# A change to a kernel

A Trainium2 kernel in raw Bass. Each change is traced through the code before it is run; then its result is given, and at the end why.

## The inputs

From the reference program:

~~~python
D_MODEL = 1024
BATCH = 1
SEQ = 256
DEPTH = 2
GRID_W = 64
CTX_LEN = 256
N_EVEN = (DEPTH + 1) // 2
N_ODD = DEPTH // 2
N_MOD = 6
NORM_EPS = 1e-6
ROPE_BASE = 10000.0
Q_BLOCK = 128
NEG_INF = -1e30
A_GROUPS = 4
A_GROUP_DIM = 128
A_WIDTH = A_GROUPS * A_GROUP_DIM
CHUNK = 128
B_HEADS = 4
B_HEAD_DIM = 64
B_WIDTH = B_HEADS * 2 * B_HEAD_DIM
EVEN_IN = 2 * A_WIDTH + 3 * B_WIDTH
C_HEADS = 8
C_HEAD_DIM = 64
C_WIDTH = C_HEADS * C_HEAD_DIM
WIN_H = 8
WIN_W = 16
D_HEADS = 4
D_NOPE = 64
D_ROPE = 32
D_VDIM = 128
Q_LORA = 256
KV_LORA = 128
D_WIDTH = D_HEADS * D_VDIM
ODD_IN = 3 * C_WIDTH + Q_LORA + KV_LORA + D_ROPE
MIX_WIDTH = A_WIDTH + B_WIDTH
D_FF = 2816
N_EXPERTS = 8
TOP_K = 2
D_FF_EXPERT = 3584
kernel_name = 'hybrid_diffusion_trunk'
~~~

The reference program's inputs, by name, type and shape:

~~~text
x: float32 [1, 256, 1024]
c: float32 [1, 1024]
ctx: float32 [1, 256, 1024]
c_ctx: float32 [1024]
w_mod: float32 [2, 1024, 6144]
b_mod: float32 [2, 6144]
norm_g: float32 [2, 4, 1024]
ev_w_in: float32 [1, 1024, 2560]
ev_w_out: float32 [1, 1024, 1024]
sgu_w: float32 [1, 4, 128, 128]
sgu_b: float32 [1, 4, 128]
sgu_g: float32 [1, 512]
diff_lq1: float32 [1, 64]
diff_lk1: float32 [1, 64]
diff_lq2: float32 [1, 64]
diff_lk2: float32 [1, 64]
diff_subln_g: float32 [1, 128]
ffn_w1: float32 [1, 1024, 2816]
ffn_w3: float32 [1, 1024, 2816]
ffn_w2: float32 [1, 2816, 1024]
od_w_in: float32 [1, 1024, 1952]
od_w_out: float32 [1, 1024, 1024]
na_rpb: float32 [1, 8, 15, 31]
mla_gq: float32 [1, 256]
mla_w_uq: float32 [1, 256, 384]
mla_gkv: float32 [1, 128]
mla_w_ukv: float32 [1, 128, 768]
router_w: float32 [1, 1024, 8]
moe_w1: float32 [1, 8, 1024, 3584]
moe_w3: float32 [1, 8, 1024, 3584]
moe_w2: float32 [1, 8, 3584, 1024]
~~~

## The kernel

This version passes the check below. Parts that the changes do not touch are left out, as marked.

~~~python
import math
import numpy as np
import concourse.bass as bass
from concourse import mybir
from contextlib import ExitStack
F32 = mybir.dt.float32
F32R = mybir.dt.float32r
I32 = mybir.dt.int32
U32 = mybir.dt.uint32
ALU = mybir.AluOpType
ACT = mybir.ActivationFunctionType
AX = mybir.AxisListType.X
P = 128
D = 1024
KT = D // P
CTX = 256
TOK = 512
SEQ = 256
TT = TOK // P
EPS = 1e-6
GRID = 64
WIN_W = 16
RPB_W = 31
ROWS = SEQ // GRID
REPEAT = GRID + 1
A_W = 512
EV_IN = 2560
OD_IN = 1952
FF = 2816
FT = FF // P
NE = 8
FFE = 3584
JE = FFE // 512
UNIT = 2048
NRAW = 6
NSPLIT = 2
NSP_E = 3
CAP = 128
LAM_INIT = 0.8 - 0.6 * math.exp(-0.3 * 0)
C_ID, C_ONE, C_R0, C_R1, C_TRI, C_IOTA, C_MASK, C_NEG = 0, 128, 256, 384, 480, 608, 736, 800
C_SEL = 864
C_ALL = 896
V_NG, V_C, V_GQ, V_GKV, V_SUB, V_SG, V_ALL = 0, 64, 80, 82, 83, 84, 88
# ... lines 44 to 64 left out
    def angles(dim):
        n = dim // 4
        inv = (1.0 / (np.float32(10000.0) ** (np.arange(n, dtype=np.float32) / np.float32(n)))).astype(np.float32)
        row, col = (t // GRID).astype(np.float32), (t % GRID).astype(np.float32)
        return np.concatenate([row[:, None] * inv, col[:, None] * inv], axis=-1).astype(np.float32)
# ... lines 70 to 77 left out
    def cols(m, c0, n=256):
        return [(0, (KT, n), m.rearrange("(k p) n -> p k n", p=P)[:, :, c0:c0 + n])]
    def mods(l, m0, m1):
        return [("split", f"mod{l}", cols(w["w_mod"][l], 256 * m)) for m in range(m0, m1)]
# ... lines 82 to 90 left out
    down = w["ffn_w2"][0].rearrange("(k p) n -> p k n", p=P)
    units += [("split", "down", [(0, (2, D), down[:, 2 * s:2 * s + 2, :])]) for s in range(FT // 2)]
    od = w["od_w_in"][0]
# ... lines 94 to 101 left out
NORMS = ["n0", "sub0", "sub1", "sub2", "sub3", "n1", "n2", "n3", "n4", "cq", "ckv", "n5", "n6", "n7"]
def expert_order():
    order = [("a", 0), ("b", 0)]
    for j in range(1, JE):
        order += [("a", j), ("b", j), ("d", j - 1)]
    return order + [("d", JE - 1)]
ORDER = expert_order()
NU = 2 * len(ORDER)
XBANK = (7, 2)
CBANK = (6, 7, 2, 3)
def trunk(nc, w, out):
    ctx = ExitStack()
    with ctx:
        def sb(name, shape, dt=F32):
            return ctx.enter_context(nc.sbuf_tensor(name, shape, dt))
        sems = {}
        def S(name):
            if name not in sems:
                sems[name] = ctx.enter_context(nc.semaphore(name))
            return sems[name]
        RAW = sb("raw_weights", [P, NRAW, UNIT])
        SPH = sb("split_high", [P, NSPLIT, UNIT], F32R)
        SPL = sb("split_low", [P, NSPLIT, UNIT], F32R)
        X = sb("residual", [P, KT, TOK])
        HH = sb("h_high", [P, KT, TOK], F32R)
        HL = sb("h_low", [P, KT, TOK], F32R)
        Y = sb("y", [P, KT, TOK])
        CON = sb("constants", [P, C_ALL])
        TAB = sb("angles", [P, 4, SEQ])
        IDR = sb("ident_r", [P, P], F32R)
        BM = sb("b_mod_cols", [P, 96])
        VC = sb("vector_cols", [P, V_ALL])
        SC = sb("silu_c", [P, KT, 2])
        SCR = sb("silu_c_halves", [P, 4 * KT + P], F32R)
        MROW = sb("mod_row_buffers", [36, 512])
        MT = sb("mod_tiles", [64, 2, P])
        MOD = sb("modulation", [P, 2, 48, 2])
        VEC = sb("affine", [P, 2, 4, KT, 2])
        SM = sb("small", [P, 64])
        OVS = ExitStack()
        OV = OVS.enter_context(nc.sbuf_tensor("overlay", [P, 12288], F32))
        OVS.close()
        MP = sb("expert_onehot", [P, 2, NE + 1, CAP], F32R)
        MPT = sb("expert_onehot_t", [P, NE + 1, SEQ], F32R)
        XEH, XEL = sb("xe_high", [P, KT, CAP], F32R), sb("xe_low", [P, KT, CAP], F32R)
        GTH, GTL = sb("gt_high", [P, 2, 512], F32R), sb("gt_low", [P, 2, 512], F32R)
        YEH, YEL = sb("ye_high", [P, D], F32R), sb("ye_low", [P, D], F32R)
        PS = [ctx.enter_context(nc.psum_tensor(f"bank{i}", [P, 512], F32)) for i in range(8)]
        ident, ones = CON[:, C_ID:C_ID + P], CON[:, C_ONE:C_ONE + P]
        tri = CON[:, C_TRI:C_TRI + P]
        def ov(a, n, *shape):
            v = OV[:, a:a + n]
            if len(shape) == 2:
                return v.rearrange("p (a b) -> p a b", a=shape[0])
            return v
        SQ, TMP, HF, RS = ov(0, 1024, 2, 512), ov(1024, 1024, 2, 512), ov(2048, 1024, 2, 512), ov(3072, 512)
        QK, V, U = ov(0, 4096, 8, 512), ov(4096, 2048, 4, 512), ov(6144, 2048, 4, 512)
        SV, OUN = ov(8192, 2048, 4, 512), ov(10240, 2048, 4, 512)
        WST, SBB = Y[:, 7, :], Y[:, 6, :]
        PB = Y[:, 0:4, :]
        PT = Y[:, 4:6, :]
        QC, KC, VCT = ov(0, 1024, 4, 256), ov(1024, 2048, 4, 512), ov(3072, 2048, 4, 512)
        CQ, CKV = ov(5120, 512, 2, 256), ov(5632, 512)
        KD, VD, QD = ov(6144, 2048, 4, 512), ov(8192, 2048, 4, 512), ov(10240, 1024, 4, 256)
        BT = ov(11264, 512, 2, 256)
        G = ov(0, FT * 512, FT, 512)
        HFULL = Y[:, :, 256:512]
        YACC = Y[:, :, 0:256]
        HTH = HH[:, 0:4, :].rearrange("p (t f) n -> p t (f n)", t=2)
        HTL = HL[:, 0:4, :].rearrange("p (t f) n -> p t (f n)", t=2)
        YG, GE, SIL = X[:, 0:4, 0:256], X[:, 4:6, 0:256], X[:, 6:8, 0:256]
        RT = ov(10752, 512)
        OUTT = ov(4096, 2048, 2, 1024)
        UNITS = weight_units(w)
        need, count = [], [0] * NRAW
        release, ns, nd = [], 0, 0
        split_at, direct_at = [], []
        of = {}
        full_after = []
        for r, (kind, stage, parts) in enumerate(UNITS):
            count[r % NRAW] += 16 * len(parts)
            need.append(count[r % NRAW])
            if kind == "split":
                of.setdefault(stage, []).append(ns)
                full_after.append((full_after[-1] if ns else 0)
                                  + (0 if stage == "down" else 1 if stage[:3] == "mod" else 2))
                ns += 1
                split_at.append(r)
                release.append(("split_low_done", ns))
            elif kind == "latent":
                latent_at = r
                release.append(("mla_full", 12))
            else:
                nd += 1
                direct_at.append(r)
                release.append(("direct_used", nd))
        stage_of = [UNITS[r][1] for r in split_at]
        def run(stage):
            s, last, out_, i = of[stage][0], of[stage][-1], [], 0
            while s <= last or (s < ns and stage_of[s][:3] == "mod"):
                mod = stage_of[s][:3] == "mod"
                out_.append((s, None if mod else i))
                i += not mod
                s += 1
            return out_
        mod_index = {s: i for i, s in enumerate(of["mod0"] + of["mod1"])}
        def raw_of(r):
            return RAW[:, r % NRAW, :]
        def esplit(u):
            g = u % NSP_E
            if g < NSPLIT:
                return SPH[:, g, :], SPL[:, g, :]
            return (HH[:, 4:8, :].rearrange("p a b -> p (a b)"), HL[:, 4:8, :].rearrange("p a b -> p (a b)"))
        def item_used(b, e, i):
            return S("e_slots"), e * NU + (b * NE * NU + NSP_E + 2 * i + 2)
        def halves(c0):
            return [(0, 0, 256), (1, 256, 512)] if c0 == 0 else [(1, 0, 256)]
        def norm(name, nt, src, width, dim, ready, scratch=(SQ, RS)):
            return dict(name=name, nt=nt, src=src, width=width, dim=dim, ready=ready, sq=scratch[0], rs=scratch[1])
        def xs(c0):
            return lambda t: X[:, t, c0:TOK]
        def ys(c0):
            return lambda t: Y[:, t, c0:TOK]
        N = {
# ... lines 226 to 245 left out
        def norm_root(name):
            return S("norm_root"), N[name]["index"] + 1
        def act_square(act, n, t):
            act.wait_ge(S(n["ready"][0]), n["ready"][1](t))
            if t >= 2:
                act.wait_ge(S("squares_used"), n["tiles_before"] + t - 1)
            act.activation(n["sq"][:, t % 2, :n["width"]], n["src"](t), ACT.Square).then_inc(S("squares"), 1)
        def act_squares(act, n):
            for t in range(n["nt"]):
                act_square(act, n, t)
        def act_root(act, n):
            act.wait_ge(S("squares_used"), n["tiles_before"] + n["nt"])
            act.activation(n["rs"][:, :n["width"]], PS[6][:, :n["width"]], ACT.Sqrt,
                           bias=SM[:, 0:1], scale=1.0 / n["dim"]).then_inc(S("norm_root"), 1)
        def pe_sum(pe, n, t):
            pe.wait_ge(S("squares"), n["tiles_before"] + t + 1)
            pe.matmul(PS[6][:, :n["width"]], ones, n["sq"][:, t % 2, :n["width"]],
                      start=(t == 0), stop=(t == n["nt"] - 1)).then_inc(S("squares_used"), 1)
        def pe_sums(pe, n):
            for t in range(n["nt"]):
                pe_sum(pe, n, t)
        own_steps = [0]
        def link(dve, ins):
            own_steps[0] += 1
            ins.then_inc(S("vector_step"), 1)
            dve.wait_ge(S("vector_step"), own_steps[0])
        def dve_rstd(dve, n):
            dve.wait_ge(*norm_root(n["name"]))
            r = n["rs"][:, :n["width"]]
            link(dve, dve.reciprocal(r, r))
        def mod_vectors(l, which):
            return VEC[:, l, 2 * which], MOD[:, l, 24 * which:24 * which + 8]
        def dve_modulate(dve, n, c0, full=False):
            nt, wd = n["nt"], n["width"]
            def tmp(t):
                if t >= 2:
                    dve.wait_ge(S(n["name"] + "_h"), t - 1)
                dve.tensor_tensor(TMP[:, t % 2, :wd], n["src"](t), RS[:, :wd], ALU.mult)\
                   .then_inc(S(n["name"] + "_tmp"), 1)
            tmp(0)
            tmp(1)
            for t in range(nt):
                if not full:
                    dve.wait_ge(S(n["name"] + "_hh"), t + 1)
                    dve.tensor_tensor(HL[:, t, c0:TOK], HF[:, t % 2, :wd], HH[:, t, c0:TOK].bitcast(F32),
                                      ALU.subtract).then_inc(S(n["name"] + "_hl"), 1)
                if t + 2 < nt:
                    tmp(t + 2)
        def act_modulate(act, n, l, which, c0, full=False):
# ... lines 295 to 311 left out
            def tmp(t):
                dve.tensor_tensor(TMP[:, t % 2, :wd], n["src"](t), RS[:, :wd], ALU.mult)\
                   .then_inc(S(n["name"] + "_tmp"), 1)
# ... lines 315 to 323 left out
                    last = dve.scalar_tensor_tensor(xt, TMP[:, t % 2, a0:a1], gg[:, t, v:v + 1], xt,
                                                    ALU.mult, ALU.add)
                last.then_inc(S(n["name"] + "_res"), 1)
        def act_split(act, s):
            r = split_at[s]
            act.wait_ge(S(f"raw{r % NRAW}"), need[r])
            if s >= NSPLIT:
                act.wait_ge(*unit_used(s - NSPLIT))
            act.activation(SPH[:, s % NSPLIT, :], raw_of(r), ACT.Copy).then_inc(S("split_high_done"), 1)
        def dve_split(dve, s):
            dve.wait_ge(S("split_high_done"), s + 1)
            dve.tensor_tensor(SPL[:, s % NSPLIT, :], raw_of(split_at[s]), SPH[:, s % NSPLIT, :].bitcast(F32),
                              ALU.subtract).then_inc(S("split_low_done"), 1)
        def upto(eng, one):
            at = [0]
            def to(s):
                while at[0] <= min(s, ns - 1):
                    one(eng, at[0])
                    at[0] += 1
            return to
        def three(pe, ps, wh, wl, xh, xl, first, last):
            pe.matmul(ps, wh, xh, start=first, stop=False)
            pe.matmul(ps, wh, xl, start=False, stop=False)
            return pe.matmul(ps, wl, xh, start=False, stop=last)
        def bank_full(s, j):
            return S("bank_full"), full_after[s] - 1 + j
        def unit_used(s):
            if s in of["down"]:
                return S("gk_used"), 2 * of["down"].index(s) + 2
            return S("bank_full"), full_after[s]
        def gemm_unit(pe, s, kind, c0, banks, free, hready=None, offs=(0, 128)):
            hi, lo = SPH[:, s % NSPLIT, :], SPL[:, s % NSPLIT, :]
            pe.wait_ge(S("split_low_done"), s + 1)
            for j in range(2):
                if free[j] is not None:
                    pe.wait_ge(*free[j])
                parts = 1 if kind == "f" else 2
                for q in range(parts):
                    for k in range(KT):
                        if hready is not None and j == 0 and q == 0:
                            pe.wait_ge(S(hready), k + 1)
                        if kind == "f":
                            a = slice(256 * k + offs[j], 256 * k + offs[j] + P)
                            m = three(pe, banks[j][:, :TOK - c0], hi[:, a], lo[:, a], HH[:, k, c0:TOK],
                                      HL[:, k, c0:TOK], k == 0, k == KT - 1)
                        else:
                            tt = 2 * j + q
                            a, b = slice(P * tt, P * tt + P), slice(256 * k, 256 * k + 256)
                            m = three(pe, banks[j][:, 256 * q:256 * q + 256], HH[:, k, a], HL[:, k, a],
                                      hi[:, b], lo[:, b], k == 0, k == KT - 1)
                if j == 0:
                    m.then_inc(S("bank_full"), 1)
            m.then_inc(S("bank_full"), 1)
        def pe_mod(pe, s):
            i = mod_index[s]
            if i % 2 == 0 and i >= 2:
                pe.wait_ge(S("mod_rows"), i // 2)
            pe.wait_ge(S("split_low_done"), s + 1)
            o = PS[7][:, 256 * (i % 2):256 * (i % 2) + 256]
            for k in range(KT):
                for half in (SPH, SPL):
                    last = pe.matmul(o, SCR[:, 4 * k:4 * k + P], half[:, s % NSPLIT, 256 * k:256 * k + 256],
                                     start=(k == 0 and half is SPH), stop=(k == KT - 1 and half is SPL))
            last.then_inc(S("bank_full"), 1)
        def act_mod(act, s):
            i = mod_index[s]
            if i % 2 == 0:
                return
            n = i // 2
            act.wait_ge(*unit_used(s))
            if n >= 6:
                act.wait_ge(S(f"mod_moved{n % 2}"), 64 * ((n - 4) // 2))
# ... lines 396 to 398 left out
            if n < 4:
                move_rows(act, n, f"first_moved{n % 2}")
        def move_rows(eng, n, moved):
            eng.wait_ge(S("mod_rows"), n + 1)
            if n >= 8 and n % 4 == 0:
                eng.wait_ge(S("mod_full"), n // 4 - 1)
            for r in range(4):
                eng.dma_start(MT[16 * r + 4 * (n % 4):16 * r + 4 * (n % 4) + 4, (n // 4) % 2, :],
                               MROW[32 * (n % 2) + r:32 * (n % 2) + r + 1, :].rearrange("r (m c) -> r m c", m=4))\
                    .then_inc(S(moved), 16)
        def pe_mod_third(pe, t):
            for b in range(2):
                if t == 0:
                    pe.wait_ge(S(f"first_moved{b}"), 64 * 2)
                else:
                    pe.wait_ge(S(f"mod_moved{b}"), 64 * 2 * t)
            pe.matmul(PS[6][:, 0:32], MT[0:64, t % 2, :], CON[0:64, C_SEL:C_SEL + 32],
                      start=True, stop=True).then_inc(S("mod_full"), 1)
        def dve_mod_third(dve, t):
            l, m0 = t // 3, 16 * (t % 3)
            dve.wait_ge(S("mod_full"), t + 1)
            dve.tensor_tensor(MOD[:, l, m0:m0 + 16, :], PS[6][:, 0:32].rearrange("p (m v) -> p m v", v=2),
                              BM[:, 48 * l + m0:48 * l + m0 + 16].rearrange("p (m o) -> p m o", o=1)
                              .to_broadcast([P, 16, 2]), ALU.add).then_inc(S("mod_evac"), 1)
            dve.wait_ge(S("mod_evac"), t + 1)
        def dve_affine(dve, l, which, plus_one, m):
            g = VC[:, V_NG + 8 * (4 * l + which):V_NG + 8 * (4 * l + which) + 8]\
                .rearrange("p (m o) -> p m o", o=1).to_broadcast([P, KT, 2])
            return dve.scalar_tensor_tensor(VEC[:, l, which], MOD[:, l, m:m + 8, :], plus_one, g, ALU.add, ALU.mult)
# ... lines 428 to 450 left out
        NB_ = len(att1) - 8
        def pe_attention(pe, a, units):
            def scores(i):
                u = units[i]
                if i >= 2:
                    pe.wait_ge(S(f"exp{a}"), i - 1)
                for m in range(len(u["q"])):
                    last = pe.matmul(PS[2 * (i % 2) + m][:, :P * u["nk"]], u["q"][m], u["k"][m],
                                     start=True, stop=True)
                last.then_inc(S(f"scores{a}"), 1)
# ... lines 461 to 564 left out
        def pe_sgu(pe, g):
            if g >= 2:
                pe.wait_ge(S("sgu_mixed"), g - 1)
            for t in range(TT):
                last = pe.matmul(PS[2 + g % 2][:, P * t:P * t + P], SV[:, t, P * g:P * g + P], WST[:, P * g:P * g + P],
                                 start=True, stop=True)
            last.then_inc(S("sgu_full"), 1)
        def dve_sgu(dve, g):
            t1 = Y[:, 4 + g % 2, :]
            dve.wait_ge(S("sgu_full"), g + 1)
            if g >= 2:
                dve.wait_ge(S("sgu_out"), g - 1)
            bias = SBB[:, P * g:P * g + P].rearrange("p (o n) -> p o n", o=1).to_broadcast([P, TT, P])
            dve.scalar_tensor_tensor(t1.rearrange("p (t n) -> p t n", t=TT),
                                     PS[2 + g % 2][:, :].rearrange("p (t n) -> p t n", t=TT),
                                     VC[:, V_SG + g:V_SG + g + 1], bias, ALU.mult, ALU.add)\
               .then_inc(S("sgu_mixed"), 1)
            dve.wait_ge(S("sgu_mixed"), g + 1)
            dve.tensor_tensor(U[:, g, :], t1, U[:, g, :], ALU.mult).then_inc(S("sgu_out"), 1)
        def ropes(l):
            if l == 0:
                return [(QK[:, t, CTX:TOK], CON[:, C_R0:C_R0 + P], TAB[:, 0, :], TAB[:, 1, :]) for t in range(8)]
            r, c, s = CON[0:96, C_R1:C_R1 + 96], TAB[0:96, 2, :], TAB[0:96, 3, :]
            return [(QD[0:96, h, :], r, c, s) for h in range(4)] + [(KD[0:96, h, CTX:TOK], r, c, s) for h in range(4)]
        def pe_rope(pe, l, ready, tiles=range(8)):
            for i in tiles:
                x, r, c, s = ropes(l)[i]
                pe.wait_ge(*ready(i))
                if i >= 2:
                    pe.wait_ge(S(f"rot_sin{l}"), i - 1)
                pe.matmul(PS[4 + i % 2][0:x.shape[0], :SEQ], r, x, start=True, stop=True).then_inc(S(f"rot{l}"), 1)
        def dve_rope(dve, l, tiles=range(8)):
            for i in tiles:
                x, r, c, s = ropes(l)[i]
                n = x.shape[0]
                t1, t2 = Y[0:n, i % 2, 0:256], Y[0:n, i % 2, 256:512]
                dve.wait_ge(S(f"rot{l}"), i + 1)
                if i >= 2:
                    dve.wait_ge(S(f"roped{l}"), i - 1)
                dve.tensor_tensor(t1, PS[4 + i % 2][0:n, :SEQ], s, ALU.mult).then_inc(S(f"rot_sin{l}"), 1)
                link(dve, dve.tensor_tensor(t2, x, c, ALU.mult))
                dve.wait_ge(S(f"rot_sin{l}"), i + 1)
                dve.tensor_tensor(x, t1, t2, ALU.add).then_inc(S(f"roped{l}"), 1)
        block = ctx.enter_context(nc.Block())
        @block.sync
        def _(sp):
# ... lines 611 to 624 left out
            def load(r):
                for off, shape, src in UNITS[r][2]:
                    n = int(np.prod(shape))
                    dst = raw_of(r)[:, off:off + n]
                    if len(shape) == 2:
                        dst = dst.rearrange("p (k n) -> p k n", k=shape[0])
                    sp.dma_start(dst, src).then_inc(S(f"raw{r % NRAW}"), 16)
            def expert_load(b, e, u):
                kind, j = ORDER[u // 2]
                i = u % 2
                if kind == "d":
                    src = w["moe_w2"][0][e].rearrange("(k p) n -> p k n", p=P)[:, 4 * j + 2 * i:4 * j + 2 * i + 2, :]
                    dst = RAW[:, u % NRAW, :].rearrange("p (k n) -> p k n", k=2)
                else:
                    m = w["moe_w1" if kind == "a" else "moe_w3"][0][e].rearrange("(k p) n -> p k n", p=P)
                    src = m[:, 4 * i:4 * i + 4, 512 * j:512 * j + 512]
                    dst = RAW[:, u % NRAW, :].rearrange("p (k n) -> p k n", k=4)
                sp.dma_start(dst, src).then_inc(S(f"eraw{u % NRAW}"), 16)
            def experts(b):
                g0 = b * NE * NU
                for u in range(NRAW):
# ... lines 646 to 648 left out
                    else:
                        sp.wait_ge(S("e_low"), g0 - NRAW + u + 1)
                    expert_load(b, 0, u)
                with sp.Fori(0, NE - 1) as e:
# ... lines 653 to 707 left out
        def _(act):
# ... lines 709 to 729 left out
            for g, s in run("ev"):
# ... lines 731 to 734 left out
                for j in range(2):
                    act.wait_ge(*bank_full(g, j))
                    b = PS[j]
                    if s < 2:
# ... lines 739 to 746 left out
                        dst = V[:, 2 * j:2 * j + 2, 256 * (s - 8):256 * (s - 7)]
                        act.activation(dst, b[:, :].rearrange("p (t n) -> p t n", t=2), ACT.Copy)\
                           .then_inc(S("ev_evac"), 1)
                if s == 4:
                    act.wait_ge(S("sgu_var"), 1)
                    act.activation(SM[:, 36:40], SM[:, 32:40].rearrange("p (t c) -> p t c", c=2)[:, :, 1] if False
                                   else SM[:, 28:32], ACT.Sqrt, bias=SM[:, 0:1]).then_inc(S("sgu_std"), 1)
            act.wait_ge(*unit_used(of["ev"][-1]))
            for g in range(4):
                act.wait_ge(S("sgu_out"), g + 1)
# ... lines 757 to 767 left out
            for g, s in run("evo"):
                to(g + 1)
                for j in range(2):
                    act.wait_ge(*bank_full(g, j))
                    act.activation(Y[:, 2 * s + j, :], PS[j][:, :], ACT.Copy).then_inc(S("y_evac0"), 1)
            act_squares(act, N["n1"])
            act_root(act, N["n1"])
            act_squares(act, N["n2"])
            act_root(act, N["n2"])
            act_modulate(act, N["n2"], 0, 1, 0)
            for g, s in run("up"):
# ... lines 779 to 782 left out
                if s % 2 == 0:
                    p = s // 2
                    for j in range(2):
                        act.wait_ge(*bank_full(g, j))
                        if p >= 2:
                            act.wait_ge(S("g_done"), 2 * (p - 2) + j + 1)
                        act.activation(Y[:, 2 * (p % 2) + j, :], PS[(4 * p + j) % 6][:, :], ACT.Silu)\
                           .then_inc(S("silu_done"), 1)
            for k in range(FT):
                act.wait_ge(S("g_done"), k + 1)
                if k == 0:
                    act.wait_ge(*unit_used(of["up"][-1]))
                if k >= 4:
                    act.wait_ge(S("gk_used"), k - 3)
                act.activation(HH[:, k % 4, :], G[:, k, :], ACT.Copy).then_inc(S("gk_high"), 1)
                if k % 2 == 1:
                    to(of["down"][k // 2] + 1)
            act.wait_ge(S("gk_used"), FT)
            for m in range(4):
                act.activation(Y[:, m, :], PS[m][:, :], ACT.Copy).then_inc(S("ffn_evac"), 1)
            act_squares(act, N["n3"])
            act_root(act, N["n3"])
            act_squares(act, N["n4"])
            act_root(act, N["n4"])
            act_modulate(act, N["n4"], 1, 0, 0)
            for g, s in run("od"):
# ... lines 809 to 812 left out
                for j in range(2):
                    act.wait_ge(*bank_full(g, j))
                    b = PS[j]
                    if s < 2:
# ... lines 817 to 828 left out
                        for h in range(4):
                            last = act.activation(KD[64:96, h, :], b[96:128, :], ACT.Copy)
                        last.then_inc(S("od_evac"), 1)
            for n in ("cq", "ckv"):
                act_squares(act, N[n])
                act_root(act, N[n])
            for i in range(12):
# ... lines 836 to 841 left out
                else:
                    act.activation(VD[:, i - 8, :], b[:, :], ACT.Copy).then_inc(S("mla_evac"), 1)
            act.wait_ge(*unit_used(of["odo"][0] - 1))
            act_attention(act, 1, att1)
            for g, s in run("odo"):
                to(g + 1)
                for j in range(2):
                    act.wait_ge(*bank_full(g, j))
                    act.activation(Y[:, 2 * s + j, 256:512], PS[j][:, :SEQ], ACT.Copy).then_inc(S("y_evac1"), 1)
            act_squares(act, N["n5"])
            act_root(act, N["n5"])
            act_squares(act, N["n6"])
            act_root(act, N["n6"])
            act_modulate(act, N["n6"], 1, 1, 256, full=True)
# ... lines 856 to 861 left out
            def experts(b):
# ... lines 863 to 867 left out
                def xe_high(e, r):
                    act.wait_ge(S("xe_full"), e * 2 + (2 * (NE + 1) * b + r + 1))
                    act.activation(XEH[:, 4 * r:4 * r + 4, :], PS[XBANK[r]][:, :].rearrange("p (f n) -> p f n", f=4),
                                   ACT.Copy).then_inc(S("xe_high"), 1)
                def gt_high(e, j):
                    act.wait_ge(S("gt_full"), e * JE + (JE * NE * b + j + 1))
                    act.activation(GTH[:, j % 2, :], PS[6][:, :], ACT.Copy).then_inc(S("gt_high"), 1)
                def ye_high(e):
                    for c in range(2):
                        act.wait_ge(S("yg"), e * 2 + (2 * (NE + 1) * b + c + 1))
                        act.activation(YEH[:, 512 * c:512 * c + 512], YG[:, 2 * c:2 * c + 2, :], ACT.Copy)\
                           .then_inc(S("ye_high"), 1)
                xe_high(0, 0)
                xe_high(0, 1)
                with act.Fori(0, NE) as e:
                    for i, (kind, j) in enumerate(ORDER):
                        for u in (2 * i, 2 * i + 1):
                            act.wait_ge(S(f"eraw{u % NRAW}"), e * (16 * NU // NRAW)
                                        + (16 * (NE * NU // NRAW) * b + 16 * (u // NRAW + 1)))
                            act.wait_ge(S("e_slots"), e * NU + (g0 + u + 1))
                            act.activation(esplit(u)[0], RAW[:, u % NRAW, :], ACT.Copy).then_inc(S("e_high"), 1)
                        if i == 0:
                            ye_high(e)
# ... lines 891 to 915 left out
        def _(dve):
# ... lines 917 to 937 left out
            dve.tensor_tensor(scr[:, :, 2:4], SC[:, :, :], scr[:, :, 0:2].bitcast(F32), ALU.subtract)\
               .then_inc(S("silu_low"), 1)
            to = upto(dve, dve_split)
            for f in range(KT):
                dve.wait_ge(S("x_full"), f + 1)
                dve.tensor_copy(X[:, f, :], PS[f % 2][:, :]).then_inc(S("x_in"), 1)
                to(f)
            to(KT)
            dve.wait_ge(S("direct_used"), 1)
            dve.wait_ge(S("x_in"), KT)
            dve.tensor_copy(WST, PS[2][:, :]).then_inc(S("wst"), 1)
# ... lines 949 to 983 left out
            dve_affine(dve, 0, 3, 0.0, 40).then_inc(S("affine"), 1)
            dve.wait_ge(*unit_used(of["ev"][-1]))
            for g in range(4):
                dve.wait_ge(S("sgu_high"), g + 1)
# ... lines 988 to 1005 left out
            for g, s in run("up"):
                to(g + 1)
                if s is not None and s % 2 == 1:
                    p = s // 2
                    for j in range(2):
                        dve.wait_ge(*bank_full(g, j))
                        dve.wait_ge(S("silu_done"), 2 * p + j + 1)
                        dve.tensor_tensor(G[:, 2 * p + j, :], PS[(4 * p + 2 + j) % 6][:, :],
                                          Y[:, 2 * (p % 2) + j, :], ALU.mult).then_inc(S("g_done"), 1)
                if s == 19:
                    dve_mod_third(dve, 3)
                    dve_affine(dve, 1, 0, 1.0, 8).then_inc(S("affine"), 1)
            dve.wait_ge(S("g_done"), FT)
            for k in range(FT):
                dve.wait_ge(S("gk_high"), k + 1)
                dve.tensor_tensor(HL[:, k % 4, :], G[:, k, :], HH[:, k % 4, :].bitcast(F32), ALU.subtract)\
                   .then_inc(S("gk_low"), 1)
                if k % 2 == 1:
                    to(of["down"][k // 2] + 1)
            dve.wait_ge(S("gk_used"), FT)
            for m in range(4, 8):
                dve.tensor_copy(Y[:, m, :], PS[m][:, :]).then_inc(S("ffn_evac"), 1)
# ... lines 1028 to 1057 left out
            LG, MX = RT[:, 0:16].rearrange("p (t e) -> p t e", t=2), RT[:, 16:32].rearrange("p (t e) -> p t e", t=2)
            IX = RT[:, 32:48].bitcast(U32).rearrange("p (t e) -> p t e", t=2)
            IF = RT[:, 48:64].rearrange("p (t e) -> p t e", t=2)
            EXP, DIF, G1, G2 = RT[:, 64:66], RT[:, 66:68], RT[:, 68:70], RT[:, 70:72]
            SEL = RT[:, 80:96].rearrange("p (t e) -> p t e", t=2)
            GATE = RT[:, 96:112].rearrange("p (t e) -> p t e", t=2)
            T1 = RT[:, 112:128].rearrange("p (t e) -> p t e", t=2)
            T2 = RT[:, 128:144].rearrange("p (t e) -> p t e", t=2)
            POS = RT[:, 144:160].rearrange("p (t e) -> p t e", t=2)
            CNT, GSL = RT[:, 160:168], RT[:, 176:185]
# ... lines 1068 to 1074 left out
            link(dve, last)
            dve.tensor_tensor(DIF, MX[:, :, 1], MX[:, :, 0], ALU.subtract).then_inc(S("top_diff"), 1)
            link(dve, dve.tensor_copy(IF, IX))
            iota8 = CON[:, C_IOTA:C_IOTA + NE]
# ... lines 1079 to 1141 left out
                def gather(e):
                    for r in range(4):
                        dve.wait_ge(S("comb_full"), e * 4 + (4 * (NE + 1) * b + r + 1))
                        acc = YACC[:, 2 * r:2 * r + 2, :]
                        dve.tensor_tensor(acc, PS[CBANK[r]][:, :].rearrange("p (f n) -> p f n", f=2), acc, ALU.add)\
                           .then_inc(S("comb_done"), 1)
                def xe_low(e, r):
                    dve.wait_ge(S("xe_high"), e * 2 + (2 * (NE + 1) * b + r + 1))
                    dve.tensor_tensor(XEL[:, 4 * r:4 * r + 4, :], PS[XBANK[r]][:, :].rearrange("p (f n) -> p f n", f=4),
                                      XEH[:, 4 * r:4 * r + 4, :].bitcast(F32), ALU.subtract)\
                       .then_inc(S("xe_low"), 1)
                def gt_low(e, j):
                    dve.wait_ge(S("gt_high"), e * JE + (JE * NE * b + j + 1))
                    dve.tensor_tensor(GTL[:, j % 2, :], PS[6][:, :], GTH[:, j % 2, :].bitcast(F32), ALU.subtract)\
                       .then_inc(S("gt_low"), 1)
# ... lines 1157 to 1195 left out
        def _(pe):
# ... lines 1197 to 1199 left out
            pe.transpose(PS[1][:, 0:V_ALL], OV[0:V_ALL, P:2 * P], CON[0:V_ALL, C_ID:C_ID + V_ALL])\
              .then_inc(S("cols_full"), 1)
            pe.wait_ge(S("raw0"), need[0])
            for g in range(4):
                last = pe.transpose(PS[2][:, P * g:P * g + P], raw_of(0)[:, P * g:P * g + P], ident)
# ... lines 1205 to 1240 left out
            pe.wait_ge(S("roped0"), 8)
            pe.wait_ge(S("mod_evac"), 3)
            pe_attention(pe, 0, att0)
            for h in range(4):
                if h >= 1:
                    pe.wait_ge(*norm_root(f"sub{h - 1}"))
                pe_sums(pe, N[f"sub{h}"])
            for g, s in run("evo"):
                free = [(S("y_evac0"), 2 * s - 1 + j) if s else None for j in range(2)]
                gemm_unit(pe, g, "f", 0, PS, free, "mix0" if s == 0 else None)
            pe_sums(pe, N["n1"])
            pe.wait_ge(*norm_root("n1"))
            pe_sums(pe, N["n2"])
            for g, s in run("up"):
                if s is None:
# ... lines 1256 to 1264 left out
                gemm_unit(pe, g, "f", 0, [PS[(2 * s + j) % 6] for j in range(2)], free, "n2_hl" if s == 0 else None)
            pe.wait_ge(S("mod_evac"), 4)
            pe.wait_ge(S("g_done"), FT)
            for d in range(FT // 2):
                s = of["down"][d]
                hi, lo = SPH[:, s % NSPLIT, :], SPL[:, s % NSPLIT, :]
                pe.wait_ge(S("split_low_done"), s + 1)
                for r in range(2):
                    k = 2 * d + r
                    pe.wait_ge(S("gk_low"), k + 1)
                    for m in range(8):
                        a = slice(D * r + P * m, D * r + P * m + P)
                        last = three(pe, PS[m][:, :], hi[:, a], lo[:, a], HH[:, k % 4, :], HL[:, k % 4, :],
                                     k == 0, k == FT - 1)
                    last.then_inc(S("gk_used"), 1)
            pe.wait_ge(S("ffn_evac"), 8)
            pe_sums(pe, N["n3"])
            pe.wait_ge(*norm_root("n3"))
            pe_sums(pe, N["n4"])
            for g, s in run("od"):
# ... lines 1285 to 1291 left out
                gemm_unit(pe, g, kind, c0, PS, free, "n4_hl" if s == 0 else None,
                          offs=(96, 128) if s == 7 else (0, 128))
            pe.wait_ge(S("mod_evac"), 5)
            pe_sums(pe, N["cq"])
            pe.wait_ge(*norm_root("cq"))
# ... lines 1297 to 1299 left out
            r = latent_at
            pe.wait_ge(S(f"raw{r % NRAW}"), need[r])
            uq, ukv = raw_of(r)[:, 0:768].rearrange("p (k n) -> p k n", k=2), raw_of(r)[:, 768:1536]
            for i in range(12):
# ... lines 1304 to 1326 left out
            for g, s in run("odo"):
                free = [(S("y_evac1"), 2 * s - 1 + j) if s else None for j in range(2)]
                if s == 0:
                    pe.wait_ge(S("o_evac1"), len(att1))
                gemm_unit(pe, g, "f", 256, PS, free)
            pe.wait_ge(S("mod_evac"), 6)
            pe_sums(pe, N["n5"])
            pe.wait_ge(*norm_root("n5"))
            pe_sums(pe, N["n6"])
            r = direct_at[-1]
            pe.wait_ge(S(f"raw{r % NRAW}"), need[r])
            rw = raw_of(r)[:, 0:64].rearrange("p (k n) -> p k n", k=KT)
            pe.wait_ge(S("n6_h"), KT)
            for t in range(2):
# ... lines 1341 to 1351 left out
            SEL = RT[:, 80:96].rearrange("p (t e) -> p t e", t=2)
            GATE = RT[:, 96:112].rearrange("p (t e) -> p t e", t=2)
# ... lines 1354 to 1361 left out
            def experts(b):
# ... lines 1363 to 1377 left out
                def dispatch(e, r):
                    for f in range(4):
                        n = 0
                        for t in range(2):
                            for half in (HTH, HTL):
                                k = P * (4 * r + f)
                                rhs = MP[:, t, e, :] if isinstance(e, int) else \
                                    MP[:, t, bass.ds(e, 1), :].rearrange("p a n -> p (a n)")
                                last = pe.matmul(PS[XBANK[r]][:, P * f:P * f + P], half[:, t, k:k + P], rhs,
                                                 start=(n == 0), stop=(n == 3))
                                n += 1
                    last.then_inc(S("xe_full"), 1)
# ... lines 1390 to 1409 left out
                def turn(e, j):
                    pe.wait_ge(S("ge_free"), e * JE + (JE * NE * b + j + 2))
                    if j >= 1:
                        pe.wait_ge(S("gt_low"), e * JE + (JE * NE * b + j))
                    g = GE
                    for k in range(4):
                        src = g[:, k // 2, P * (k % 2):P * (k % 2) + P]
                        last = pe.transpose(PS[6][:, P * k:P * k + P], src, ident)
                    last.then_inc(S("gt_full"), 1)
                def down(e, i, j):
                    pe.wait_ge(S("gt_low"), e * JE + (JE * NE * b + j + 1))
                    for q in range(2):
# ... lines 1422 to 1434 left out
                def combine(e):
                    for r in range(4):
                        pe.wait_ge(S("ye_low"), e * 2 + (2 * (NE + 1) * b + r // 2 + 1))
                        for f in range(2):
                            k = P * (2 * r + f)
                            o = PS[CBANK[r]][:, 256 * f:256 * f + 256]
                            rhs = MPT[:, e, :] if isinstance(e, int) else \
                                MPT[:, bass.ds(e, 1), :].rearrange("p a n -> p (a n)")
                            pe.matmul(o, YEH[:, k:k + P], rhs, start=True, stop=False)
                            last = pe.matmul(o, YEL[:, k:k + P], rhs, start=False, stop=True)
                        last.then_inc(S("comb_full"), 1)
                with pe.Fori(0, NE) as e:
                    pe.wait_ge(S("xe_low"), e * 2 + (2 * (NE + 1) * b + 2))
                    for i, (kind, j) in enumerate(ORDER):
# ... lines 1449 to 1460 left out
                        elif j < JE - 1:
                            down(e, i, j).then_inc(S("e_slots"), 1)
                            if j == JE - 2:
                                dispatch(e + 1, 0)
                                turn(e, JE - 1)
                                dispatch(e + 1, 1)
                        else:
                            down(e, i, j).then_inc(S("e_slots"), 1)
                combine(NE)
            pe.sem_inc(S("ge_free"), 1)
# ... lines 1471 to 1481 left out
_INS = ["x", "c", "ctx", "c_ctx", "w_mod", "b_mod", "norm_g", "ev_w_in", "ev_w_out", "sgu_w", "sgu_b", "sgu_g",
# ... lines 1483 to 1485 left out
def kernel(**inputs):
# ... lines 1487 to 1491 left out
    arrays["rpb"] = np.ascontiguousarray(np.tile(used, (1, 1, REPEAT)))
    arrays["consts"], arrays["angles"] = constants()
    w = {}
    for n, a in arrays.items():
        w[n] = nc.dram_tensor(f"in_{n}", a.shape, mybir.dt.from_np(a.dtype), kind="ExternalInput").ap()
    out = nc.dram_tensor("out_0", (1, SEQ, D), F32, kind="ExternalOutput").ap()
# ... lines 1498 to 1501 left out
~~~

## The check

Each version is built for the chip and then run in the instruction-level simulator with its race detector on. The run must end, and the outputs must be finite and agree with the reference within bounds. A version can fail by a data race, a semaphore race, a deadlock, NaN or inf, wrong values, a read of memory that it has not written, or a refusal by the build. The simulator fills memory that was never written with NaN and refuses most reads of bytes that still belong to an earlier tile.

## Change 1, to the kernel above

~~~diff
--- before.py
+++ after.py
@@ -187,7 +187,7 @@
                                   + (0 if stage == "down" else 1 if stage[:3] == "mod" else 2))
                 ns += 1
                 split_at.append(r)
-                release.append(("split_low_done", ns))
+                release.append(("split_low_done", 2 * ns))
             elif kind == "latent":
                 latent_at = r
                 release.append(("mla_full", 12))
@@ -204,6 +204,7 @@
                 i += not mod
                 s += 1
             return out_
+        token_major = [of["ev"][i] for i in (2, 3, 8, 9)] + [of["od"][i] for i in (4, 5)]
         mod_index = {s: i for i, s in enumerate(of["mod0"] + of["mod1"])}
         def raw_of(r):
             return RAW[:, r % NRAW, :]
@@ -264,6 +265,10 @@
         def pe_sums(pe, n):
             for t in range(n["nt"]):
                 pe_sum(pe, n, t)
+        def pe_sum_pair(pe, n, s):
+            if s >= 0:
+                pe_sum(pe, n, 2 * s)
+                pe_sum(pe, n, 2 * s + 1)
         own_steps = [0]
         def link(dve, ins):
             own_steps[0] += 1
@@ -324,21 +329,35 @@
                     last = dve.scalar_tensor_tensor(xt, TMP[:, t % 2, a0:a1], gg[:, t, v:v + 1], xt,
                                                     ALU.mult, ALU.add)
                 last.then_inc(S(n["name"] + "_res"), 1)
-        def act_split(act, s):
+        def half_of(s, j, a):
+            if s in of["down"]:
+                return a[:, D * j:D * j + D]
+            return a.rearrange("p (k n) -> p k n", k=KT)[:, :, P * j:P * j + P]
+        def half_free(s, j):
+            old = s - NSPLIT
+            if s in of["down"] and old in of["down"]:
+                return S("gk_used"), 2 * of["down"].index(old) + j + 1
+            if s in of["down"] or old in of["down"] or old in token_major:
+                return unit_used(old)
+            return bank_full(old, j) if stage_of[old][:3] != "mod" else unit_used(old)
+        def act_split(act, s, j):
             r = split_at[s]
-            act.wait_ge(S(f"raw{r % NRAW}"), need[r])
+            if j == 0:
+                act.wait_ge(S(f"raw{r % NRAW}"), need[r])
             if s >= NSPLIT:
-                act.wait_ge(*unit_used(s - NSPLIT))
-            act.activation(SPH[:, s % NSPLIT, :], raw_of(r), ACT.Copy).then_inc(S("split_high_done"), 1)
-        def dve_split(dve, s):
-            dve.wait_ge(S("split_high_done"), s + 1)
-            dve.tensor_tensor(SPL[:, s % NSPLIT, :], raw_of(split_at[s]), SPH[:, s % NSPLIT, :].bitcast(F32),
-                              ALU.subtract).then_inc(S("split_low_done"), 1)
+                act.wait_ge(*half_free(s, j))
+            act.activation(half_of(s, j, SPH[:, s % NSPLIT, :]), half_of(s, j, raw_of(r)), ACT.Copy)\
+               .then_inc(S("split_high_done"), 1)
+        def dve_split(dve, s, j):
+            dve.wait_ge(S("split_high_done"), 2 * s + j + 1)
+            dve.tensor_tensor(half_of(s, j, SPL[:, s % NSPLIT, :]), half_of(s, j, raw_of(split_at[s])),
+                              half_of(s, j, SPH[:, s % NSPLIT, :]).bitcast(F32), ALU.subtract)\
+               .then_inc(S("split_low_done"), 1)
         def upto(eng, one):
             at = [0]
-            def to(s):
-                while at[0] <= min(s, ns - 1):
-                    one(eng, at[0])
+            def to(s, j=1):
+                while at[0] <= min(2 * s + j, 2 * ns - 1):
+                    one(eng, at[0] // 2, at[0] % 2)
                     at[0] += 1
             return to
         def three(pe, ps, wh, wl, xh, xl, first, last):
@@ -353,8 +372,8 @@
             return S("bank_full"), full_after[s]
         def gemm_unit(pe, s, kind, c0, banks, free, hready=None, offs=(0, 128)):
             hi, lo = SPH[:, s % NSPLIT, :], SPL[:, s % NSPLIT, :]
-            pe.wait_ge(S("split_low_done"), s + 1)
             for j in range(2):
+                pe.wait_ge(S("split_low_done"), 2 * s + (1 if kind == "f" and j == 0 else 2))
                 if free[j] is not None:
                     pe.wait_ge(*free[j])
                 parts = 1 if kind == "f" else 2
@@ -378,7 +397,7 @@
             i = mod_index[s]
             if i % 2 == 0 and i >= 2:
                 pe.wait_ge(S("mod_rows"), i // 2)
-            pe.wait_ge(S("split_low_done"), s + 1)
+            pe.wait_ge(S("split_low_done"), 2 * s + 2)
             o = PS[7][:, 256 * (i % 2):256 * (i % 2) + 256]
             for k in range(KT):
                 for half in (SPH, SPL):
@@ -747,6 +766,7 @@
                         dst = V[:, 2 * j:2 * j + 2, 256 * (s - 8):256 * (s - 7)]
                         act.activation(dst, b[:, :].rearrange("p (t n) -> p t n", t=2), ACT.Copy)\
                            .then_inc(S("ev_evac"), 1)
+                    to(g + 2, j)
                 if s == 4:
                     act.wait_ge(S("sgu_var"), 1)
                     act.activation(SM[:, 36:40], SM[:, 32:40].rearrange("p (t c) -> p t c", c=2)[:, :, 1] if False
@@ -770,7 +790,9 @@
                 for j in range(2):
                     act.wait_ge(*bank_full(g, j))
                     act.activation(Y[:, 2 * s + j, :], PS[j][:, :], ACT.Copy).then_inc(S("y_evac0"), 1)
-            act_squares(act, N["n1"])
+                    to(g + 2, j)
+                for j in range(2):
+                    act_square(act, N["n1"], 2 * s + j)
             act_root(act, N["n1"])
             act_squares(act, N["n2"])
             act_root(act, N["n2"])
@@ -788,6 +810,9 @@
                             act.wait_ge(S("g_done"), 2 * (p - 2) + j + 1)
                         act.activation(Y[:, 2 * (p % 2) + j, :], PS[(4 * p + j) % 6][:, :], ACT.Silu)\
                            .then_inc(S("silu_done"), 1)
+                        to(g + 2, j)
+                else:
+                    to(g + 2)
             for k in range(FT):
                 act.wait_ge(S("g_done"), k + 1)
                 if k == 0:
@@ -795,8 +820,7 @@
                 if k >= 4:
                     act.wait_ge(S("gk_used"), k - 3)
                 act.activation(HH[:, k % 4, :], G[:, k, :], ACT.Copy).then_inc(S("gk_high"), 1)
-                if k % 2 == 1:
-                    to(of["down"][k // 2] + 1)
+                to(of["down"][k // 2] + 1, k % 2)
             act.wait_ge(S("gk_used"), FT)
             for m in range(4):
                 act.activation(Y[:, m, :], PS[m][:, :], ACT.Copy).then_inc(S("ffn_evac"), 1)
@@ -829,6 +853,7 @@
                         for h in range(4):
                             last = act.activation(KD[64:96, h, :], b[96:128, :], ACT.Copy)
                         last.then_inc(S("od_evac"), 1)
+                    to(g + 2, j)
             for n in ("cq", "ckv"):
                 act_squares(act, N[n])
                 act_root(act, N[n])
@@ -848,7 +873,9 @@
                 for j in range(2):
                     act.wait_ge(*bank_full(g, j))
                     act.activation(Y[:, 2 * s + j, 256:512], PS[j][:, :SEQ], ACT.Copy).then_inc(S("y_evac1"), 1)
-            act_squares(act, N["n5"])
+                    to(g + 2, j)
+                for j in range(2):
+                    act_square(act, N["n5"], 2 * s + j)
             act_root(act, N["n5"])
             act_squares(act, N["n6"])
             act_root(act, N["n6"])
@@ -941,8 +968,7 @@
             for f in range(KT):
                 dve.wait_ge(S("x_full"), f + 1)
                 dve.tensor_copy(X[:, f, :], PS[f % 2][:, :]).then_inc(S("x_in"), 1)
-                to(f)
-            to(KT)
+                to(f + 1)
             dve.wait_ge(S("direct_used"), 1)
             dve.wait_ge(S("x_in"), KT)
             dve.tensor_copy(WST, PS[2][:, :]).then_inc(S("wst"), 1)
@@ -1012,6 +1038,7 @@
                         dve.wait_ge(S("silu_done"), 2 * p + j + 1)
                         dve.tensor_tensor(G[:, 2 * p + j, :], PS[(4 * p + 2 + j) % 6][:, :],
                                           Y[:, 2 * (p % 2) + j, :], ALU.mult).then_inc(S("g_done"), 1)
+                        to(g + 2, j)
                 if s == 19:
                     dve_mod_third(dve, 3)
                     dve_affine(dve, 1, 0, 1.0, 8).then_inc(S("affine"), 1)
@@ -1020,8 +1047,7 @@
                 dve.wait_ge(S("gk_high"), k + 1)
                 dve.tensor_tensor(HL[:, k % 4, :], G[:, k, :], HH[:, k % 4, :].bitcast(F32), ALU.subtract)\
                    .then_inc(S("gk_low"), 1)
-                if k % 2 == 1:
-                    to(of["down"][k // 2] + 1)
+                to(of["down"][k // 2] + 1, k % 2)
             dve.wait_ge(S("gk_used"), FT)
             for m in range(4, 8):
                 dve.tensor_copy(Y[:, m, :], PS[m][:, :]).then_inc(S("ffn_evac"), 1)
@@ -1248,7 +1274,8 @@
             for g, s in run("evo"):
                 free = [(S("y_evac0"), 2 * s - 1 + j) if s else None for j in range(2)]
                 gemm_unit(pe, g, "f", 0, PS, free, "mix0" if s == 0 else None)
-            pe_sums(pe, N["n1"])
+                pe_sum_pair(pe, N["n1"], s - 1)
+            pe_sum_pair(pe, N["n1"], 3)
             pe.wait_ge(*norm_root("n1"))
             pe_sums(pe, N["n2"])
             for g, s in run("up"):
@@ -1268,9 +1295,9 @@
             for d in range(FT // 2):
                 s = of["down"][d]
                 hi, lo = SPH[:, s % NSPLIT, :], SPL[:, s % NSPLIT, :]
-                pe.wait_ge(S("split_low_done"), s + 1)
                 for r in range(2):
                     k = 2 * d + r
+                    pe.wait_ge(S("split_low_done"), 2 * s + r + 1)
                     pe.wait_ge(S("gk_low"), k + 1)
                     for m in range(8):
                         a = slice(D * r + P * m, D * r + P * m + P)
@@ -1328,9 +1355,10 @@
                 free = [(S("y_evac1"), 2 * s - 1 + j) if s else None for j in range(2)]
                 if s == 0:
                     pe.wait_ge(S("o_evac1"), len(att1))
+                    pe.wait_ge(S("mod_evac"), 6)
                 gemm_unit(pe, g, "f", 256, PS, free)
-            pe.wait_ge(S("mod_evac"), 6)
-            pe_sums(pe, N["n5"])
+                pe_sum_pair(pe, N["n5"], s - 1)
+            pe_sum_pair(pe, N["n5"], 3)
             pe.wait_ge(*norm_root("n5"))
             pe_sums(pe, N["n6"])
             r = direct_at[-1]
~~~

### Trace

1. Hunks in order.
 - Release: `split_low_done` target becomes `2 * ns`. `token_major` names ev units 2, 3, 8, 9 and od units 4, 5. `pe_sum_pair` is new.
 - `half_of`, `half_free`, `act_split`, `dve_split`, `upto`: each unit of SPH/SPL is split in two instructions, with `split_high_done` and `split_low_done` counted per half.
 - `gemm_unit`: the wait moves inside the `j` loop, with 2s+1 for kind "f" at j=0 and 2s+2 otherwise. `pe_mod` waits for 2s+2.
 - ACT: `to(g + 2, j)` in the ev, evo, up, od and odo loops; squares of n1 and n5 go inside the loops; down uses `to(.., k % 2)`.
 - DVE: `to(f + 1)` in the prologue, `to(g + 2, j)` in up, a half step in down.
 - PE: sums of n1 and n5 (bank 6) interleave with evo and odo; down waits per half; the `mod_evac` 6 wait moves to odo s=0.

2. Do the counts agree? Before, unit s gave one increment, and the release was ns after `ns += 1`. Now unit 0 gives low values 1 and 2 and the release is 2; unit 1 gives 3 and 4 and the release is 4. `upto` with `to(s)` has j=1, so it reaches step 2s+1, which is both halves of unit s; the cap is 2·ns−1. `dve_split` at (s=0, j=1) waits for high ≥ 2, and ACT issues the halves in the same order. `pe_mod` waits for 2s+2, both halves. The counts are consistent.

3. Layouts. For a non-down unit, `half_of` views 2048 as (k=8, n=256) and takes columns 128j to 128j+127 of each k. `gemm_unit` addresses `256 * k + offs[j]` for 128 columns. With offs (0,128), j=0 touches only columns 0–127 (half 0) and j=1 only 128–255 (half 1). For down, `half_of` takes D·j to D·j+1023; PE at r reads `D * r + P * m`, at most 1023 within that half, and waits for `2 * s + r + 1`. Both match.

4. Token-major use. The kind other than "f" reads `hi[:, b]` with b = 256k to 256k+255, both halves in each j. The wait is 2s+2 at j=0, so the whole unit is ready. On release, `half_free` sends `token_major` units to `unit_used`, so neither half is overwritten before j=1 ends. Printed ACT code evacuates ev s=8, 9 into V token by token, consistent with the list. Closed, except that the od kind selection is in omitted lines.

5. Does every "f" call use offs (0,128)? No: od calls `offs=(96, 128) if s == 7 else (0, 128)`. For s=7, j=0 reads columns 96–223 of each 256-column block and j=1 reads 128–255. The reason is visible: OD_IN is 1952, so a last full block would start at 1696; offset 96 is column 1792, the 128 ckv columns, and rows 96–127 of the second bank are columns 1920–1951, copied by `KD[64:96, h, :], b[96:128, :]`. Those are output-feature rows in partitions, so s=7 is kind "f" by its evacuation; it is also outside `token_major`.

6. With s=7 as unit index g, PE at j=0 waits for `split_low_done` ≥ 2g+1. That value is reached when DVE has finished half 0 of SPL, columns 0–127. The matmul's stationary operands are `hi[:, a]` and `lo[:, a]` with a = 256k+96 to 256k+223. Columns 128–223 of every k belong to half 1, written by `act_split(act, g, 1)` into SPH and `dve_split(dve, g, 1)` into SPL. DVE's half 1 brings the semaphore to 2g+2, which PE only demands at j=1. So the first `three` calls read 96 of their 128 columns from bytes that this wait does not cover. Before the change the wait was for the whole unit, which covered the odd offset.

7. Could another wait close it? The other waits in that call are `free[0]` and, for s=0 only, `n4_hl`. The `free` expression for od is in omitted lines. A natural target is an evacuation count of an earlier unit. An ACT evacuation queued after `to(g, 1)` could place the SPH half 1 write before it. It says nothing about SPL: DVE waits for high 2g+2, then writes low half 1, and the only increment published for that write is the 2g+2 one. Closing it would need PE to wait, directly or through another engine, on that increment or on a later DVE one; none is printed before this matmul. The PE queue itself orders nothing against DVE, as the Trainium skill's architecture page states that engines run in parallel and synchronize only through semaphores.

8. Release side of the same unit. A later unit's half 0 waits for `bank_full(old, 0)`; the last reader of columns 0–127 in od s=7 is j=0. Half 1 waits for `bank_full(old, 1)`, and columns 128–255 are read until j=1. That direction holds.

9. New early splits: could ACT block itself with `to(g + 2, j)`? After evacuating bank j of g, half j of g+2, if that is not a `down` unit, needs `bank_full(g, j)`, just waited for. For token-major g, or a `down` unit g+2, it needs `unit_used(g)`, which waits for PE's j=1; the split of g has been issued already, and PE needs nothing later from ACT as far as printed. In up, the even and odd branches likewise wait on g itself. No cycle appears.

10. Interleaved n1 sums: `pe_sum_pair(.., s - 1)` after gemm s waits for squares of tiles 2s−2 and 2s−1; ACT issues them after evacuating unit s−1, and its `squares_used` wait for t−1 refers to the pair before. Trip s=0 passes −1 and skips; the pair 3 follows the loop, 8 tiles in all. Bank 6 is not among PS[0], PS[1]. For n5, bank 6 is shared with `pe_mod_third`; the moved wait `mod_evac` 6 precedes every odo sum. Where third 5 is issued is in omitted lines. The DVE prologue's `to(f + 1)` runs one unit earlier; the PE order there is also omitted.

11. Weighing: the one exposed access is the od s=7, j=0 weight read of columns 128–223, chiefly in SPL, against DVE's half 1 subtract. It is unordered by printed lines on every schedule, whether or not the timing happens to give right values. A race detector should report that pair first. The remaining doubt lies in the omitted od `free` list. The forecast is a data race.

Verdict before the run: it fails with a data race (chance of passing: 7 in 100).

### Result

The version failed with a data race.

~~~text
RaceCondition: Single-core race (core 0)
READ(split_high) without proper synchronization with prior op WRITE(split_high) which is Activation instruction #517, but this READ is only synchronized with Activation instructions through #516.
Prior Instruction I-2579 : ACT Activation wait:S[bank_full]>=131 out=[dt.float32r@split_high_set+128:[[4096, 128], [256, 8], [1, 128]]] in=[dt.float32@raw_weights_set+10368:[[12288, 128], [256, 8], [1, 128]], 0, 1, 0] func=ActivationFunctionType.Copy  update:S[split_high_done]++1
Current Instruction I-10308 :  PE Matmult wait:S[od_evac]>=13 out=[dt.float32@bank0_set:[[512, 128], [1, 512]]] in=[dt.float32r@h_high_set:[[4096, 128], [1, 512]], dt.float32r@split_high_set+96:[[4096, 128], [1, 128]]] start_tensor_calc=True stop_tensor_calc=False tile_size=(128, 128) tile_position=(0, 0) 
~~~

## Trying a fix

Step 6 found this fault: PE's Matmult I-10308 reads `split_high_set+96`, 128 columns, while Activation #517 (I-2579) writes the half at `split_high_set+128`; PE is synchronized only through #516. `gemm_unit` must await both halves whenever `offs[0]` is nonzero.

~~~diff
--- before.py
+++ after.py
@@ -374,5 +374,5 @@
             hi, lo = SPH[:, s % NSPLIT, :], SPL[:, s % NSPLIT, :]
             for j in range(2):
-                pe.wait_ge(S("split_low_done"), 2 * s + (1 if kind == "f" and j == 0 else 2))
+                pe.wait_ge(S("split_low_done"), 2 * s + (1 if kind == "f" and j == 0 and offs[0] == 0 else 2))
                 if free[j] is not None:
                     pe.wait_ge(*free[j])
~~~

For od unit 7, `j == 0` now waits for 2s+2, which follows both halves in `split_high` and `split_low`. Every other "f" call keeps offset 0 and its half wait. Half 1 depends on an earlier unit's `bank_full`, so no cycle with this matmul appears. The main risk is a second fault in later code, such as the moved `mod_evac` wait, whose DVE order is likely sound but not printed. Chance of passing: 86 in 100.

The patched version passed the check.

The pass bears out the diagnosis, though the patched version was not run on a chip. The patch cures the fault: the first bank of od unit 7 now waits for both halves it reads, and gives up only an early start on half 0. "Every other "f" call keeps offset 0" rests partly on the left-out ev call. The moved `mod_evac` wait passed only together with the rest.

## Why change 1 failed

A wait on a partial count covers only the columns finished by that count, so, unless another wait orders the remaining writes, it must follow the reader's window, not the loop index `j`. Before the change, the whole-unit wait `s + 1` protected any offset. The Trainium skill's architecture overview states that engines run in parallel and synchronize only through semaphores, so a chip could read stale weights too (not run).

The trace in hindsight. Steps 5 to 7 decided it, and they hold on recount. Step 7 left open whether a left-out `free` wait could place the SPH write first; the message settles that it does not, since the `od_evac` wait is there and the read is still unordered. Step 11 is false in expecting the SPL read against DVE's subtract to be reported first: the message names the SPH read against ACT's write; the SPL pair remains likely, not shown. Step 5's inference that s=7 is kind "f" is confirmed by the `h_high` moving operand. Steps 4, 7 and 10 rested partly on left-out lines, and said so. In the patched version's run the check found no cycle or second race from the early splits and the interleaved sums, which fits step 9, and step 10 as far as it went.

To carry over. When a whole-buffer wait is split into per-half waits, compare every reader's actual column window, including special offsets such as `offs=(96, 128)`, with the half boundary, rather than tying the wait to the loop index.
